# A change to a kernel

A Trainium2 kernel in Tile. Each change is traced through the code before it is run; then its result is given, and at the end why.

## The inputs

From the reference program:

~~~python
D_MODEL = 1024
BATCH = 1
SEQ = 1024
DEPTH = 1
CONV_CH = D_MODEL
CONV_WIDTH = 31
RET_HEADS = 4
RET_QK_DIM = 256
RET_V_DIM = 512
RET_QK = RET_HEADS * RET_QK_DIM
RET_V = RET_HEADS * RET_V_DIM
RET_CHUNK = 128
ROPE_BASE = 10000.0
NORM_EPS = 1e-6
LN_EPS = 1e-5
SPLIT_SIZES = (
    CONV_CH,
    CONV_CH,
    CONV_CH,
    RET_QK,
    RET_QK,
    RET_V,
    RET_V,
    D_MODEL,
    D_MODEL,
)
IN_COLS = int(sum(SPLIT_SIZES))
SPLIT_POINTS = tuple(int(s) for s in np.cumsum(SPLIT_SIZES)[:-1])
kernel_name = "hybrid_conformer_conv_retention_gated_block"
_first_inputs = setup_inputs
_narrow_inputs = setup_inputs
~~~

The reference program's inputs, by name, type and shape:

~~~text
x: float32 [1, 1024, 1024]
norm_gain: float32 [1, 1024]
w_in: float32 [1, 1024, 11264]
conv_dw_w: float32 [1, 31, 1024]
conv_dw_b: float32 [1, 1024]
conv_ln_g: float32 [1, 1024]
conv_ln_b: float32 [1, 1024]
w_conv_proj: float32 [1, 1024, 1024]
ret_gn_g: float32 [1, 2048]
w_ret_proj: float32 [1, 2048, 1024]
w_out: float32 [1, 1024, 1024]
final_gain: float32 [1024]
~~~

## The kernel

This version passes the check below.

~~~python
from collections import deque
from contextlib import ExitStack
import concourse.bass as bass
import concourse.tile as tile
from concourse import mybir
from concourse._compat import with_exitstack
F32 = mybir.dt.float32
F32R = mybir.dt.float32r
AF = mybir.ActivationFunctionType
ALU = mybir.AluOpType
S, D, P = 1024, 1024, 128
T = 512
NK = D // P
NC = T // P
H = 4
DK, DV = 256, 512
TAPS = 31
HALO = TAPS - 1
NORM_EPS, LN_EPS = 1e-6, 1e-5
GAMMA = [1.0 - 2.0 ** (-5 - h) for h in range(H)]
GC = [g ** P for g in GAMMA]
N_U = 33
N_R = 7
N_V = 4
N_T = 8
N_SMALL = 8 * TAPS + 8 * 4 + 16 + H + 4
W_LIVE = 6
SPLIT_AHEAD = 4
SLOT, TAP, FILL = 2.72, 1.28, 1.04
class Group:
    def __init__(self, emit, weights=(), frees=0, cost=5.1, limit=W_LIVE):
        self.emit, self.weights, self.frees, self.cost, self.limit = emit, list(weights), frees, cost, limit
@with_exitstack
def hybrid_block_kernel(
    ctx: ExitStack,
    tc: tile.TileContext,
    a: dict,
    out: bass.AP,
):
    nc = tc.nc
    sb = ctx.enter_context(tc.tile_pool(name="sb", bufs=1))
    pp = ctx.enter_context(tc.tile_pool(name="pp", bufs=8, space=bass.MemoryType.PSUM))
    dr = ctx.enter_context(tc.tile_pool(name="dr", bufs=1, space=bass.MemoryType.DRAM))
    count = [0]
    def nm(s):
        count[0] += 1
        return f"{s}_{count[0]}"
    def U(s, dt=F32, shape=(P, 1024)):
        return sb.tile(list(shape), dt, tag="U", bufs=N_U, name=nm(s))
    def R(s, shape=(P, 1024)):
        return sb.tile(list(shape), F32, tag="R", bufs=N_R, name=nm(s))
    def V(s, shape, dt=F32R):
        return sb.tile(list(shape), dt, tag="V", bufs=N_V, name=nm(s))
    def small_t(s, shape=(P, T), dt=F32):
        return sb.tile(list(shape), dt, tag="t", bufs=N_T, name=nm(s))
    def tiny(s, n, bufs=4):
        return sb.tile([P, 16], F32, tag=s, bufs=bufs, name=nm(s))[:, :n]
    def bank(tag="pt"):
        return pp.tile([P, T], F32, tag=tag, bufs=4 if tag == "pt" else 2, name=nm("ps"))
    def const(s, shape, dt=F32):
        return sb.tile(list(shape), dt, name=s)
    def scratch(s, shape):
        return dr.tile(list(shape), F32, name=s)
    small = const("small", [P, N_SMALL])
    ident = const("ident", [P, P])
    dmask = const("dmask", [P, H, P])
    ones = const("ones", [P, P])
    invd = const("invd", [P, P])
    neg_half = const("neg_half", [P, 16])
    cw = small[:, 0:248].rearrange("p (c k) -> p c k", k=TAPS)
    cb_ = small[:, 248:256]
    ln_g = small[:, 256:264]
    ln_b = small[:, 264:272]
    n_g = small[:, 272:280]
    gn_g = small[:, 280:296]
    zeta = small[:, 296:300]
    gn_eps = small[:, 300:304]
    q_d = [scratch(f"q_d{h}", (2, P, S)) for h in range(H)]
    k_d = [scratch(f"k_d{h}", (2, P, S)) for h in range(H)]
    v_d = [scratch(f"v_d{i}", (2, P, S)) for i in range(2 * H)]
    rg_d = [scratch(f"rg_d{i}", (2, P, S)) for i in range(2 * H)]
    ga_d = [scratch(f"ga_d{i}", (2, P, S)) for i in range(4)]
    gb_d = [scratch(f"gb_d{i}", (2, P, S)) for i in range(4)]
    ag_d = [scratch(f"ag_d{i}", (2, P, S)) for i in range(4)]
    co_d = [scratch(f"co_d{i}", (P, S)) for i in range(NK)]
    cd_d = [scratch(f"cd_d{i}", (P, S)) for i in range(NK)]
    u_d = [scratch(f"u_d{i}", (2, P, S)) for i in range(4)]
    state_d = [scratch(f"state_d{h}", (P, 2, T)) for h in range(H)]
    def mm(ps, l, r, start, stop, onto=False):
        nc.tensor.matmul(ps, lhsT=l, rhs=r, start=start, stop=stop, skip_group_check=onto)
    def mm3(ps, l_hi, l_lo, r_hi, r_lo, start, stop, onto=False):
        mm(ps, l_hi, r_hi, start, False, onto)
        mm(ps, l_hi, r_lo, False, False, onto)
        mm(ps, l_lo, r_hi, False, stop, onto)
    def bcast_rows(r4, dst):
        dg = small_t("dg", (P, NC, P))
        for c in range(NC):
            nc.vector.tensor_scalar(dg[:, c, :], ident, r4[:, c:c + 1], None, ALU.mult)
        ps = bank()
        mm(ps, ones, dg.rearrange("p c i -> p (c i)"), True, True)
        nc.scalar.copy(dst, ps)
    def rsqrt(var, eps, n, r=None):
        s = tiny("rs", n)
        nc.vector.tensor_scalar(s, var, eps, None, ALU.add)
        if r is None:
            r = tiny("rr", n)
        nc.gpsimd.tensor_tensor(r, s, neg_half[:, :n], ALU.pow)
        return r
    taps = deque()
    zrow = small_t("zrow", (P, T), F32R)
    nc.gpsimd.memset(zrow.bitcast(F32), 0.0)
    nc.gpsimd.memset(ones, 1.0)
    nc.gpsimd.memset(invd, 1.0 / D)
    nc.gpsimd.memset(neg_half, -0.5)
    for tag in ("pa", "pa", "pb", "pb"):
        mm(bank(tag), zrow[:, :P], zrow, True, True)
    hop = {}
    class Pair:
        def __init__(self, n1, n2, use):
            self.n1, self.n2, self.use = n1, n2, use
            self.first = self.early = False
        def load(self):
            self.N = R("N")
            w = a[self.n1[0]][self.n1[1]]
            for sl in (slice(0, T), slice(T, 2 * T)) if self.first else (slice(0, 2 * T),):
                nc.sync.dma_start(self.N[:, sl], w[:, sl])
        def load_xy(self):
            self.X, self.Y = R("X"), R("Y")
            w = a[self.n2[0]][self.n2[1]]
            nc.sync.dma_start(self.X[:, T:], w[:, :T])
            nc.sync.dma_start(self.Y[:, :T], w[:, T:])
        def prep(self):
            N = self.N
            self.op = {}
            def split(x, names, eng):
                n = len(names)
                hi, lo = U("wh", F32R, (P, n, T)), U("wl", F32R, (P, n, T))
                x = x.rearrange("p (n t) -> p n t", t=T)
                for i in range(n) if self.first else (slice(0, n),):
                    nc.scalar.copy(hi[:, i], x[:, i])
                    eng.tensor_tensor(lo[:, i], x[:, i], hi[:, i].bitcast(F32), ALU.subtract)
                for i, o in enumerate(names):
                    self.op[o] = hi[:, i, :], lo[:, i, :]
            def n_split():
                split(N, ["A11", "A12"], nc.vector)
            def s1():
                X, Y = self.X, self.Y
                nc.vector.tensor_tensor(X[:, :T], X[:, T:], Y[:, :T], ALU.add)
                w = U("ws", F32R, (P, 2, T))
                nc.scalar.copy(w[:, 0, :], X[:, :T])
                nc.vector.tensor_tensor(w[:, 1, :], X[:, :T], w[:, 0, :].bitcast(F32), ALU.subtract)
                self.op["S1"] = w[:, 0, :], w[:, 1, :]
            def g2():
                self.G = U("G")
                nc.vector.tensor_tensor(self.G.rearrange("p (n t) -> p n t", t=T),
                                        self.X.rearrange("p (n t) -> p n t", t=T),
                                        N[:, :T].unsqueeze(1).broadcast_to([P, 2, T]), ALU.subtract)
                self.X = None
            def g2_split():
                split(self.G, ["S2", "S3"], nc.vector)
            def s4():
                nc.vector.tensor_tensor(self.Y[:, T:], N[:, T:], self.G[:, :T], ALU.subtract)
                self.N = self.G = None
            def y_split():
                split(self.Y, ["A22", "S4"], nc.vector)
                self.Y = None
            return [(n_split, 1.22), (s1, 1.38), (g2, 1.22), (g2_split, 1.22), (s4, 0.69), (y_split, 1.22)]
        def run(self):
            pa, px = bank(), bank()
            def product(ps, w, h, seeded):
                wh, wl = self.op.pop(w)
                for k in range(4):
                    sl = slice(k * P, (k + 1) * P)
                    hh, hl = hop[h][k]
                    mm3(ps, wh[:, sl], wl[:, sl], hh, hl, k == 0 and not seeded, k == 3, seeded)
            def p2():
                product(pb, "A12", "B21", True)
                self.use.c(0, 0, pb)
            product(pa, "A11", "B11", False)
            pb = bank("pa")
            nc.scalar.copy(pb, pa)
            yield 0.0
            if self.early:
                p2()
                yield 0.0
            s5 = small_t("s5")
            product(px, "S1", "T1", False)
            nc.scalar.copy(s5, px)
            yield 0.0
            product(pa, "S2", "T2", True)
            pd = bank("pb")
            nc.vector.tensor_tensor(pd, pa, s5, ALU.add)
            yield 0.69
            if not self.early:
                p2()
                yield self.use.cost[0]
            product(pa, "S3", "T3", True)
            nc.scalar.copy(px, pa)
            nc.vector.tensor_tensor(s5, pa, s5, ALU.add)
            yield 0.69
            product(pd, "S4", "B22", True)
            self.use.c(0, 1, pd)
            self.use.c(1, 1, s5)
            yield self.use.cost[1]
            product(px, "A22", "T4", True)
            self.use.c(1, 0, px)
            yield self.use.cost[2]
    def flat(o):
        return o.rearrange("p h t -> p (h t)")
    class Plain:
        cost = 0.0, 0.0, 0.0
        def __init__(self, func, dst):
            self.func, self.dst = func, dst
        def c(self, d, hf, x):
            o = small_t("o") if self.func is not None or d + hf < 2 else x
            if self.func is not None:
                nc.scalar.activation(o, x, self.func)
            elif d + hf < 2:
                nc.scalar.copy(o, x)
            nc.sync.dma_start(self.dst[d][:, hf * T:(hf + 1) * T], o)
    class Rope:
        cost = 1.4, 4.0, 3.0
        def __init__(self, dst):
            self.dst = dst
            self.st = {}
        def c(self, d, hf, x):
            cos, sin = cs[hf][:, 0, :], cs[hf][:, 1, :]
            st = self.st.setdefault(hf, {})
            same, other = small_t("rs"), small_t("ro")
            nc.vector.tensor_tensor(same, x, cos, ALU.mult)
            nc.vector.tensor_tensor(other, x, sin, ALU.mult)
            st[d] = same, other
            if len(st) == 2:
                (ac, as_), (bc, bs) = st[0], st[1]
                nc.gpsimd.tensor_tensor(ac, ac, bs, ALU.subtract)
                nc.gpsimd.tensor_tensor(bc, bc, as_, ALU.add)
                for i, o in enumerate((ac, bc)):
                    nc.sync.dma_start(self.dst[i][:, hf * T:(hf + 1) * T], o)
    ln = {}
    class Conv:
        cost = 0.0, 0.69, 0.69
        def __init__(self, cb):
            self.cb = cb
            self.g = {}
        def c(self, d, hf, x):
            cb = self.cb
            if d == 0:
                self.g[hf] = small_t("sg")
                nc.scalar.activation(self.g[hf], x, AF.Sigmoid)
                if hf == 0:
                    self.u = sb.tile([P, 1088], F32, tag="u", bufs=2, name=nm("u"))
                    nc.gpsimd.memset(self.u[:, :HALO], 0.0)
                return
            u = self.u
            nc.vector.tensor_tensor(u[:, HALO + hf * T:HALO + (hf + 1) * T], x, self.g[hf], ALU.mult)
            if hf == 1:
                return
            box = []
            def first():
                box.append(U("cv"))
                nc.vector.tensor_scalar(box[0], u[:, 0:S], cw[:, cb, 0:1], cb_[:, cb:cb + 1], ALU.mult, ALU.add)
            def tap(k):
                def go():
                    o = box[0]
                    nc.vector.scalar_tensor_tensor(o, u[:, k:k + S], cw[:, cb, k:k + 1], o, ALU.mult, ALU.add)
                    if k == TAPS - 1:
                        nc.sync.dma_start(co_d[cb], o)
                        if cb == 0:
                            ln["acc"] = U("acc")
                            nc.scalar.copy(ln["acc"], o)
                        else:
                            nc.vector.tensor_tensor(ln["acc"], ln["acc"], o, ALU.add)
                        box.clear()
                return go
            taps.append((first, TAP))
            taps.extend((tap(k), TAP if k < TAPS - 1 else 2 * TAP) for k in range(1, TAPS))
    def layer_norm():
        steps = []
        def mean():
            ln["mu"] = U("mu")
            for hf in range(2):
                sl = slice(hf * T, (hf + 1) * T)
                ps = bank()
                mm(ps, invd, ln["acc"][:, sl], True, True)
                nc.scalar.copy(ln["mu"][:, sl], ps)
            ln["acc"] = None
        def load(cb, src):
            def go():
                ln["d", cb] = U("d")
                nc.sync.dma_start(ln["d", cb], src[cb])
                if src is cd_d:
                    ln["ag", cb] = U("ag")
                    nc.sync.dma_start(ln["ag", cb], ag_d[cb // 2][cb % 2])
            return go
        def center(cb):
            def go():
                d = ln.pop(("d", cb))
                nc.vector.tensor_tensor(d, d, ln["mu"], ALU.subtract)
                nc.sync.dma_start(cd_d[cb], d)
                if cb == 0:
                    ln["acc"] = U("acc")
                    nc.scalar.activation(ln["acc"], d, AF.Square)
                else:
                    q = U("q")
                    nc.scalar.activation(q, d, AF.Square)
                    nc.vector.tensor_tensor(ln["acc"], ln["acc"], q, ALU.add)
            return go
        def var():
            ps = bank()
            for c in range(2 * NC):
                mm(ps[:, c:c + 1], ln["acc"][:, c * P:(c + 1) * P], invd[:, 0:1], True, True)
            ln["r"] = rsqrt(ps[:, :2 * NC], LN_EPS, 2 * NC)
            ln["acc"] = None
        def rows():
            ln["rb"] = ln["mu"]
            for hf in range(2):
                bcast_rows(ln["r"][:, hf * NC:(hf + 1) * NC], ln["rb"][:, hf * T:(hf + 1) * T])
        def apply(cb):
            def go():
                d, ag = ln.pop(("d", cb)), ln.pop(("ag", cb))
                nc.vector.tensor_tensor(d, d, ln["rb"], ALU.mult)
                nc.scalar.activation(d, d, AF.Silu, bias=ln_b[:, cb:cb + 1], scale=ln_g[:, cb:cb + 1])
                nc.vector.tensor_tensor(d, d, ag, ALU.mult)
                nc.sync.dma_start(u_d[cb // 2][cb % 2], d)
            return go
        def step(f, cost=0.0):
            steps.append((f, cost))
        step(load(0, co_d))
        step(load(1, co_d))
        step(mean)
        for cb in range(NK):
            if cb + 2 < NK:
                step(load(cb + 2, co_d))
            step(center(cb), 2.5)
        step(load(0, cd_d))
        step(load(1, cd_d))
        step(var, 0.2)
        step(rows, 1.8)
        for cb in range(NK):
            if cb + 2 < NK:
                step(load(cb + 2, cd_d))
            step(apply(cb), 2.5)
        return steps
    def silu(name, n, dst):
        return Pair((name, 2 * n), (name, 2 * n + 1), Plain(AF.Silu, dst[n]))
    vs = [Pair(("w_v", 2 * i), ("w_v", 2 * i + 1), Plain(None, v_d[i])) for i in range(2 * H)]
    cvs = [Pair(("w_glu", cb), ("w_val", cb), Conv(cb)) for cb in range(NK)]
    ks = [Pair(("w_k", 2 * h), ("w_k", 2 * h + 1), Rope(k_d[h])) for h in range(H)]
    qs = [Pair(("w_q", 2 * h), ("w_q", 2 * h + 1), Rope(q_d[h])) for h in range(H)]
    rgs = [silu("w_rg", i, rg_d) for i in range(2 * H)]
    ags = [silu("w_ag", i, ag_d) for i in range(4)]
    gates = [Pair((n, 2 * i), (n, 2 * i + 1), Plain(AF.Sigmoid, d[i]))
             for n, d in (("w_ga", ga_d), ("w_gb", gb_d)) for i in range(4)]
    others = rgs + gates
    rest = []
    for kq, v in zip([p for x in zip(ks, qs) for p in x], vs[2:] + others[:2]):
        rest += [v, kq]
    rest += ags + others[2:]
    pairs = vs[:2] + [cvs[0]]
    cv = cvs[1:]
    for i, p in enumerate(rest):
        pairs.append(p)
        if i % 3 == 2 and cv:
            pairs.append(cv.pop(0))
    pairs[0].early = pairs[1].early = True
    pairs[0].first = True
    xt = [[None] * 4 for _ in range(2)]
    def load_x(hf, j):
        xt[hf][j] = U("x", F32, (P, 2, T))
        nc.sync.dma_start(flat(xt[hf][j]), a["xT"][hf, j])
    v_left = [N_V]
    def h_split(name, xs):
        out = []
        for x in xs:
            if v_left[0] > 0:
                v_left[0] -= 1
                t = V("h", (P, 2, 2, T))
                hi, lo = t[:, 0], t[:, 1]
            else:
                hi, lo = U("h", F32R, (P, 2, T)), U("h", F32R, (P, 2, T))
            nc.scalar.copy(hi, x)
            nc.vector.tensor_tensor(lo, x, hi.bitcast(F32), ALU.subtract)
            out += [(hi[:, k, :], lo[:, k, :]) for k in range(2)]
        hop[name] = out
    r_row = {}
    def row_stats(hf):
        ps = bank()
        q = [U("sq", F32, (P, 2, T)) for _ in range(4)]
        for j in range(4):
            nc.scalar.activation(q[j], xt[hf][j], AF.Square, scale=D ** -0.5)
            if j % 2 == 1:
                nc.vector.tensor_tensor(q[j], q[j], q[j - 1], ALU.add)
        if hf == 0:
            nc.vector.tensor_tensor(q[3], q[3], q[1], ALU.add)
            nc.vector.tensor_tensor(q[3][:, 0, :], q[3][:, 0, :], q[3][:, 1, :], ALU.add)
            todo = [q[3][:, 0, :]]
        else:
            todo = [q[j][:, k, :] for j in (1, 3) for k in range(2)]
        for n, t in enumerate(todo):
            for c in range(NC):
                mm(ps[:, c:c + 1], t[:, c * P:(c + 1) * P], ones[:, 0:1], n == 0 and c == 0, n == len(todo) - 1, True)
        r4 = rsqrt(ps[:, :NC], NORM_EPS, NC)
        dg = small_t("dg", (P, NC, P))
        for c in range(NC):
            last = nc.vector.tensor_scalar(dg[:, c, :], ident, r4[:, c:c + 1], None, ALU.mult)
        r_row[hf] = bank()
        mm(r_row[hf], ones, dg.rearrange("p c i -> p (c i)"), True, True)
        return last.ins
    def normed(hf, js):
        for j in js:
            for k in range(2):
                x = xt[hf][j][:, k, :]
                nc.vector.scalar_tensor_tensor(x, x, n_g[:, 2 * j + k:2 * j + k + 1], r_row[hf], ALU.mult, ALU.mult)
    def sums(dst, x, y):
        for j in range(2):
            nc.vector.tensor_tensor(dst[j], x[j], y[j], ALU.subtract)
    for j in range(4):
        load_x(0, j)
    nc.sync.dma_start(small, a["small"])
    nc.sync.dma_start(ident, a["ident"])
    pairs[0].load()
    for j in range(4):
        load_x(1, j)
    pairs[0].load_xy()
    pairs[1].load()
    pairs[1].load_xy()
    b11, b21, b12, b22 = xt[0][:2], xt[0][2:], xt[1][:2], xt[1][2:]
    prep0, prep1 = pairs[0].prep(), pairs[1].prep()
    run0, run1 = pairs[0].run(), pairs[1].run()
    def both():
        next(run0)
        next(run1)
    with tc.issue_after(row_stats(0)):
        prep0[0][0]()
        normed(0, (0, 1))
        h_split("B11", b11)
        row_stats(1)
        prep1[0][0]()
        normed(0, (2, 3))
        h_split("B21", b21)
        prep0[1][0]()
        prep1[1][0]()
    both()
    normed(1, (0, 1))
    sums(b11, b12, b11)
    h_split("T1", b11)
    both()
    prep0[2][0]()
    prep0[3][0]()
    normed(1, (2, 3))
    sums(b11, b22, b11)
    h_split("T2", b11)
    both()
    prep1[2][0]()
    prep1[3][0]()
    sums(b12, b12, b22)
    h_split("T3", b12)
    both()
    prep0[4][0]()
    prep0[5][0]()
    prep1[4][0]()
    prep1[5][0]()
    h_split("B22", b22)
    both()
    pairs[2].load()
    pairs[2].load_xy()
    sums(b21, b21, b11)
    h_split("T4", b21)
    both()
    prep = pairs[2].prep()
    for f, _ in prep[:4]:
        f()
    both()
    cs = [U("cs", F32, (P, 2, T)) for _ in range(2)]
    for i in range(2):
        nc.sync.dma_start(cs[i], a["cs"][i])
    nc.sync.dma_start(dmask, a["dmask"])
    pairs[3].load()
    class Weights:
        def __init__(self):
            self.seq, self.raw, self.ready, self.live = [], deque(), deque(), 0
            self.n_load = self.n_split = 0
        def load(self):
            name, idx, g = self.seq[self.n_load]
            t = R("raw")
            nc.sync.dma_start(t, a[name][idx])
            self.raw.append(t)
            self.n_load += 1
        def split(self):
            if not self.raw:
                self.load()
            name, idx, g = self.seq[self.n_split]
            t = self.raw.popleft()
            hi, lo = U("w", F32R), U("w", F32R)
            if g is None:
                nc.scalar.copy(hi, t)
                nc.vector.tensor_tensor(lo, t, hi.bitcast(F32), ALU.subtract)
            else:
                nc.scalar.activation(hi, t, AF.Copy, scale=g)
                nc.vector.scalar_tensor_tensor(lo, t, g, hi.bitcast(F32), ALU.mult, ALU.subtract)
            self.ready.append((hi, lo))
            self.n_split += 1
            self.live += 1
    ws = Weights()
    groups = []
    def add(emit, weights=(), frees=0, cost=5.1, limit=W_LIVE):
        groups.append(Group(emit, weights, frees, cost, limit))
    def two(s, src, hf):
        t = U(s, F32, (P, 2, T))
        nc.sync.dma_start(t, src[:, :, hf * T:(hf + 1) * T].rearrange("d p t -> p d t"))
        return t
    class Head:
        def __init__(self, hf, h, half):
            self.hf, self.h, self.half = hf, h, half
            self.phl = None
            self.o, self.rg = {}, {}
        def load(self):
            hf, h = self.hf, self.h
            self.k, self.q = two("k", k_d[h], hf), two("q", q_d[h], hf)
            self.vT = [two("vT", v_d[2 * h + i], hf) for i in range(2)]
        def load_rg(self, cc):
            hf, h = self.hf, self.h
            t = self.rg[cc] = U("rg", F32, (P, 2, 4, P))
            for i in range(2):
                for c in range(2):
                    tok = slice(hf * T + (2 * cc + c) * P, hf * T + (2 * cc + c + 1) * P)
                    nc.sync.dma_start(t[:, c, 2 * i:2 * i + 2, :],
                                      rg_d[2 * h + i][:, :, tok].rearrange("e p i -> p e i"))
        def keys(self):
            h, q, k = self.h, self.q, self.k
            ps = bank()
            for c in range(NC):
                sl = slice(c * P, (c + 1) * P)
                for d in range(2):
                    mm(ps[:, sl], k[:, d, sl], q[:, d, sl], d == 0, d == 1)
            s = small_t("s", (P, NC, P))
            nc.vector.tensor_tensor(s, ps.rearrange("p (c i) -> p c i", i=P),
                                    dmask[:, h:h + 1, :].broadcast_to([P, NC, P]), ALU.mult)
            self.shl = U("shl", F32R, (P, 2, T))
            sf = s.rearrange("p c i -> p (c i)")
            nc.scalar.copy(self.shl[:, 0, :], sf)
            nc.vector.tensor_tensor(self.shl[:, 1, :], sf, self.shl[:, 0, :].bitcast(F32), ALU.subtract)
            self.kt = []
            z = zeta[:, h:h + 1]
            for cp in range(2):
                ps = bank()
                for c2 in range(2):
                    c = 2 * cp + c2
                    for d in range(2):
                        nc.tensor.transpose(ps[:, (2 * c2 + d) * P:(2 * c2 + d + 1) * P],
                                            k[:, d, c * P:(c + 1) * P], ident)
                t = U("kt", F32R, (P, 2, T))
                nc.scalar.activation(t[:, 0, :], ps, AF.Copy, scale=z)
                nc.vector.scalar_tensor_tensor(t[:, 1, :], ps, z, t[:, 0, :].bitcast(F32), ALU.mult, ALU.subtract)
                self.kt.append(t)
            self.qh, self.ql = U("qhl", F32R, (P, 2, T)), U("qhl", F32R, (P, 2, T))
            nc.scalar.copy(self.qh, q)
            nc.vector.tensor_tensor(self.ql, q, self.qh.bitcast(F32), ALU.subtract)
            self.q = self.k = None
            self.v = {}
        def values(self, c0):
            for c in range(c0, c0 + 2):
                ps = bank()
                for e in range(4):
                    nc.tensor.transpose(ps[:, e * P:(e + 1) * P], self.vT[e // 2][:, e % 2, c * P:(c + 1) * P], ident)
                v = U("v", F32R, (P, 2, T))
                nc.scalar.copy(v[:, 0, :], ps)
                nc.vector.tensor_tensor(v[:, 1, :], ps, v[:, 0, :].bitcast(F32), ALU.subtract)
                self.v[c] = v
            if c0 == 2:
                self.vT = None
        def load_state(self):
            self.p0 = U("p", F32, (P, 2, T))
            nc.sync.dma_start(self.p0, state_d[self.h])
            hi, lo = U("phl", F32R, (P, 2, T)), U("phl", F32R, (P, 2, T))
            nc.scalar.copy(hi, self.p0)
            nc.vector.tensor_tensor(lo, self.p0, hi.bitcast(F32), ALU.subtract)
            self.phl = hi, lo
        def inner_cross(self, c):
            sl = slice(c * P, (c + 1) * P)
            ps = self.po = bank()
            cross = self.phl is not None
            v = self.v[c]
            mm3(ps, self.shl[:, 0, sl], self.shl[:, 1, sl], v[:, 0, :], v[:, 1, :], True, not cross)
            if cross:
                for d in range(2):
                    mm3(ps, self.qh[:, d, sl], self.ql[:, d, sl], self.phl[0][:, d, :], self.phl[1][:, d, :], False, d == 1)
            self.phl = None
            stats = tiny("bs", 6, 2)
            nc.vector.bn_stats(stats, ps)
            self.ag = tiny("ba", 2, 2)
            nc.vector.bn_aggr(self.ag, stats)
            self.r = rsqrt(self.ag[:, 1:2], gn_eps[:, self.h:self.h + 1], 1)
        def normalise(self, c):
            self.o[c] = small_t("o")
            nc.vector.tensor_scalar(self.o[c], self.po, self.ag[:, 0:1], self.r, ALU.subtract, ALU.mult)
            self.po = None
        def decay(self, c):
            if self.hf == 1 and c == 0:
                self.p = [bank("pa") for _ in range(2)]
                for d in range(2):
                    nc.scalar.activation(self.p[d], self.p0[:, d, :], AF.Copy, scale=GC[self.h])
                self.p0 = None
            elif c > 0 and not self.last(c):
                for d in range(2):
                    nc.scalar.activation(self.p[d], self.p[d], AF.Copy, scale=GC[self.h])
        def last(self, c):
            return self.hf == 1 and c == NC - 1
        def kv(self, c):
            v = self.v.pop(c)
            if self.last(c):
                self.p = None
                return
            if self.hf == 0 and c == 0:
                self.p = [bank("pa") for _ in range(2)]
            first = self.hf == 0 and c == 0
            t = self.kt[c // 2]
            for d in range(2):
                sl = slice((2 * (c % 2) + d) * P, (2 * (c % 2) + d + 1) * P)
                mm3(self.p[d], t[:, 0, sl], t[:, 1, sl], v[:, 0, :], v[:, 1, :], first, True, True)
            if c % 2 == 1:
                self.kt[c // 2] = None
            if c < NC - 1:
                hi, lo = U("phl", F32R, (P, 2, T)), U("phl", F32R, (P, 2, T))
                for d in range(2):
                    nc.scalar.copy(hi[:, d, :], self.p[d])
                for d in range(2):
                    nc.vector.tensor_tensor(lo[:, d, :], self.p[d], hi[:, d, :].bitcast(F32), ALU.subtract)
                self.phl = hi, lo
            else:
                t = U("p", F32, (P, 2, T))
                for d in range(2):
                    nc.scalar.copy(t[:, d, :], self.p[d])
                nc.sync.dma_start(state_d[self.h], t)
                self.p = None
        def o_trans(self, c):
            o = self.o.pop(c)
            ps = bank()
            for e in range(4):
                nc.tensor.transpose(ps[:, e * P:(e + 1) * P], o[:, e * P:(e + 1) * P], ident)
            if c == 0:
                self.half.oT[self.h] = [V("oT", (P, 4, T)) for _ in range(2)]
            hi, lo = [t[:, :, c * P:(c + 1) * P] for t in self.half.oT[self.h]]
            p3 = ps.rearrange("p (e i) -> p e i", i=P)
            g = self.rg[c // 2][:, c % 2]
            nc.vector.tensor_tensor(g, p3, g, ALU.mult)
            nc.scalar.copy(hi, g)
            nc.vector.tensor_tensor(lo, g, hi.bitcast(F32), ALU.subtract)
        def main(self, c):
            if c % 2 == 0:
                self.load_rg(c // 2)
            self.inner_cross(c)
            if self.hf == 1 and c == 0:
                self.decay(c)
            self.kv(c)
            self.normalise(c)
    class Half:
        def __init__(self, hf):
            self.hf = hf
            self.oT, self.gb = {}, {}
            self.yb, self.ya, self.m, self.res, self.ss = [None] * 4, [None] * 4, [None] * 4, [], []
        def ret_proj(self, h):
            st = {}
            def part(db):
                def go(w):
                    if db == 0:
                        st["w"] = w
                    if h == H - 1 and db % 2 == 0:
                        self.gb[db // 2] = two("gb", gb_d[db // 2], self.hf)
                    ps = bank("pb")
                    hi, lo = self.oT[h]
                    for e in range(4):
                        sl = slice(db * P, (db + 1) * P)
                        mm3(ps, st["w"][e][0][:, sl], st["w"][e][1][:, sl], hi[:, e, :], lo[:, e, :], e == 0, e == 3)
                    if h == 0 and db % 2 == 0:
                        self.yb[db // 2] = U("yb", F32, (P, 2, T))
                    y = self.yb[db // 2][:, db % 2, :]
                    if h == 0:
                        nc.scalar.copy(y, ps)
                    else:
                        nc.vector.tensor_tensor(y, ps, y, ALU.add)
                    if db == NK - 1:
                        del self.oT[h]
                        st.clear()
                    if h == H - 1 and db % 2 == 1:
                        self.merge(db // 2)
                return go
            def adder(db):
                return lambda: add(
                    part(db), [("w_ret", 4 * h + e, gn_g[:, 4 * h + e:4 * h + e + 1]) for e in range(4)] if db == 0 else [],
                    4 if db == 7 else 0, cost=2.6)
            return [adder(db) for db in range(8)]
        def load_u(self, w):
            self.u2 = []
            for j in range(4):
                t = two("u", u_d[j], self.hf)
                hi, lo = U("u2", F32R, (P, 2, T)), U("u2", F32R, (P, 2, T))
                nc.scalar.copy(hi, t)
                nc.vector.tensor_tensor(lo, t, hi.bitcast(F32), ALU.subtract)
                self.u2.append((hi, lo))
        def conv_proj(self, db):
            def go(w):
                if db % 2 == 0:
                    self.gat = two("ga", ga_d[db // 2], self.hf)
                ps = bank("pb")
                wh, wl = w[0]
                for k in range(NK):
                    sl = slice(k * P, (k + 1) * P)
                    hi, lo = self.u2[k // 2]
                    mm3(ps, wh[:, sl], wl[:, sl], hi[:, k % 2, :], lo[:, k % 2, :], k == 0, k == NK - 1)
                g = self.gat[:, db % 2, :]
                nc.vector.tensor_tensor(g, ps, g, ALU.mult)
                if db % 2 == 1:
                    self.ya[db // 2] = self.gat
                if db == NK - 1:
                    self.u2 = self.gat = None
            return lambda: add(go, [("w_conv", db, None)], 1)
        def merge(self, j):
            y = self.yb[j]
            nc.vector.tensor_tensor(y, y, self.gb.pop(j), ALU.mult)
            nc.vector.tensor_tensor(y, y, self.ya[j], ALU.add)
            hi, lo = U("m", F32R, (P, 2, T)), U("m", F32R, (P, 2, T))
            nc.scalar.copy(hi, y)
            nc.vector.tensor_tensor(lo, y, hi.bitcast(F32), ALU.subtract)
            self.m[j] = hi, lo
            self.yb[j] = self.ya[j] = None
        def out_proj(self, eh, c):
            hf = self.hf
            def go(w):
                if c == 0:
                    self.wo = w
                if eh == 0 and c == 0:
                    self.fg = U("fg")
                    nc.sync.dma_start(self.fg, a["fg"])
                if eh == 0:
                    x = U("res")
                    nc.sync.dma_start(x, a["x"][hf, c])
                    self.res.append(x)
                ps = bank("pb")
                tok = slice(c * P, (c + 1) * P)
                for k in range(NK):
                    sl = slice((k % 2) * T, (k % 2 + 1) * T)
                    wh, wl = self.wo[k // 2]
                    hi, lo = self.m[k // 2]
                    mm3(ps, hi[:, k % 2, tok], lo[:, k % 2, tok], wh[:, sl], wl[:, sl], k == 0, k == NK - 1)
                if eh == 0:
                    self.ss.append(tiny("ss", 2, NC + 1))
                r = self.res[c][:, eh * T:(eh + 1) * T]
                nc.vector.tensor_tensor(r, ps, r, ALU.add)
                junk = small_t("junk")
                ss = self.ss[c]
                nc.scalar.activation(junk, r, AF.Square, scale=D ** -0.5, accum_out=ss[:, eh:eh + 1])
                if eh == 1:
                    r = self.res[c]
                    var = tiny("var", 1, 2)
                    nc.vector.scalar_tensor_tensor(var, ss[:, 0:1], NORM_EPS, ss[:, 1:2], ALU.add, ALU.add)
                    rr = tiny("rv", 1, 2)
                    nc.gpsimd.tensor_tensor(rr, var, neg_half[:, 0:1], ALU.pow)
                    tok = slice(hf * T + c * P, hf * T + (c + 1) * P)
                    for i in range(2):
                        sl = slice(i * T, (i + 1) * T)
                        nc.vector.scalar_tensor_tensor(r[:, sl], r[:, sl], rr, self.fg[:, sl], ALU.mult, ALU.mult)
                        (nc.sync if i == 0 else nc.scalar).dma_start(out[tok, sl], r[:, sl])
                    self.res[c] = None
                    if c == NC - 1:
                        self.m = self.fg = None
                if c == NC - 1:
                    self.wo = None
            return lambda: add(go, [("w_out", 4 * eh + kp, None) for kp in range(4)] if c == 0 else [],
                               4 if c == NC - 1 else 0)
    halves = [Half(0), Half(1)]
    heads = [Head(hf, h, halves[hf]) for hf in range(2) for h in range(H)]
    def free(f):
        add(lambda w: f(), cost=0)
    conv = [[hv.conv_proj(db) for db in range(NK)] for hv in halves]
    ret = [[hv.ret_proj(h) for h in range(H)] for hv in halves]
    outp = [[hv.out_proj(eh, c) for eh in range(2) for c in range(NC)] for hv in halves]
    plan = {}
    for c in range(NC):
        plan[0, c] = conv[0][2 * c:2 * c + 2]
        for h in range(1, H):
            plan[h, c] = ret[0][h - 1][2 * c:2 * c + 2]
        plan[H, c] = ret[0][H - 1][4 * c:4 * c + 4] if c < 2 else outp[0][2 * c - 4:2 * c - 2]
        plan[H + 1, c] = outp[0][4 + 2 * c:6 + 2 * c] if c < 2 else ret[1][0][4 * c - 8:4 * c - 4]
        plan[H + 2, c] = ret[1][1][2 * c:2 * c + 2] + conv[1][c:c + 1]
        plan[H + 3, c] = ret[1][2][2 * c:2 * c + 2] + conv[1][NC + c:NC + c + 1]
    ahead = {(1, 4): [heads[0].load]}
    left = 0.0
    steps = deque(prep[4:])
    for i in range(2, len(pairs)):
        p = pairs[i]
        nxt = pairs[i + 1] if i + 1 < len(pairs) else None
        for n, cost in enumerate(p.run()):
            if nxt and n == 0:
                nxt.load_xy()
            if n == 3 and i + 2 < len(pairs):
                pairs[i + 2].load()
            if nxt and n == 2:
                steps.extend(nxt.prep())
            left = min(left + SLOT * FILL - cost, 4.0)
            if steps:
                f, cost = steps.popleft()
                f()
                left -= cost
            while taps and left >= taps[0][1]:
                f, cost = taps.popleft()
                f()
                left -= cost
            for f in ahead.get((len(pairs) - i, n), []):
                f()
        if isinstance(p.use, Conv) and p.use.cb == NK - 1:
            taps.extend(layer_norm())
        if p is qs[-1]:
            cs = None
    heads[0].keys()
    while taps:
        taps.popleft()[0]()
    heads[0].values(0)
    heads[0].values(2)
    halves[0].load_u(None)
    late = None
    for i, hd in enumerate(heads):
        nxt = heads[i + 1] if i + 1 < len(heads) else None
        for c in range(NC):
            todo = list(plan[i, c])
            if i == 5 and c == 3:
                free(lambda: halves[1].load_u(None))
            add(lambda w, hd=hd, c=c: hd.main(c), cost=3.4)
            if late:
                free(late)
            late = lambda hd=hd, c=c: hd.o_trans(c)
            todo.pop(0)()
            if c + 1 < NC:
                free(lambda hd=hd, c=c: hd.decay(c + 1))
            if nxt:
                free([nxt.load, nxt.keys, lambda n=nxt: n.values(0), lambda n=nxt: n.values(2)][c])
                if c == 3 and nxt.hf == 1:
                    free(nxt.load_state)
            for f in todo:
                f()
    free(late)
    for f in ret[1][H - 1] + outp[1]:
        f()
    for g in groups:
        ws.seq += g.weights
    need = 0
    for n, g in enumerate(groups):
        need += len(g.weights)
        while ws.n_split < need:
            ws.split()
        while g.cost and ws.n_split < len(ws.seq) and ws.live < g.limit and ws.n_split < need + SPLIT_AHEAD:
            ws.split()
        while g.cost and ws.n_load < len(ws.seq) and ws.n_load < ws.n_split + 4:
            ws.load()
        mine = [ws.ready.popleft() for _ in g.weights]
        g.emit(mine)
        ws.live -= g.frees
def _layout(inputs):
    import numpy as np
    f = np.float32
    x = np.ascontiguousarray(inputs["x"], dtype=f).reshape(S, D)
    w_in = np.ascontiguousarray(inputs["w_in"], dtype=f).reshape(D, 11264)
    def c_tiles(w):
        n = w.shape[1] // P
        return np.ascontiguousarray(w.reshape(NK, P, n, P).transpose(2, 1, 0, 3)).reshape(n, P, 1024)
    def t_tiles(w):
        n = w.shape[1] // T
        t = w.reshape(4, 2, P, n, T).transpose(3, 0, 2, 1, 4)
        return np.ascontiguousarray(t).reshape(4 * n, P, 1024)
    def cols(lo, n):
        return w_in[:, lo:lo + n]
    def rows(v):
        return np.asarray(v, dtype=f).reshape(-1, P).T
    r = {}
    r["w_val"], r["w_glu"], r["w_ag"] = (c_tiles(cols(i * 1024, 1024)) for i in range(3))
    r["w_q"], r["w_k"] = c_tiles(cols(3072, 1024)), c_tiles(cols(4096, 1024))
    r["w_v"], r["w_rg"] = c_tiles(cols(5120, 2048)), c_tiles(cols(7168, 2048))
    r["w_ga"], r["w_gb"] = c_tiles(cols(9216, 1024)), c_tiles(cols(10240, 1024))
    r["w_conv"] = c_tiles(np.asarray(inputs["w_conv_proj"], dtype=f).reshape(D, D))
    r["w_ret"] = np.ascontiguousarray(np.asarray(inputs["w_ret_proj"], dtype=f).reshape(16, P, 1024))
    r["w_out"] = t_tiles(np.asarray(inputs["w_out"], dtype=f).reshape(D, D))
    r["x"] = x.reshape(2, NC, P, D)
    r["xT"] = np.ascontiguousarray(x.reshape(2, T, 4, 2, P).transpose(0, 2, 4, 3, 1)).reshape(2, 4, P, 1024)
    cw = np.asarray(inputs["conv_dw_w"], dtype=f).reshape(TAPS, NK, P).transpose(2, 1, 0).reshape(P, NK * TAPS)
    i = np.arange(P, dtype=np.float64)
    zeta = np.stack([g ** (P - 1 - i) / 16.0 for g in GAMMA], axis=1).astype(f)
    gn_eps = np.stack([LN_EPS * g ** (-2.0 * (i + 1)) for g in GAMMA], axis=1).astype(f)
    r["small"] = np.ascontiguousarray(np.concatenate(
        [cw] + [rows(inputs[n]) for n in ("conv_dw_b", "conv_ln_g", "conv_ln_b", "norm_gain", "ret_gn_g")] + [zeta, gn_eps],
        axis=1))
    r["fg"] = np.ascontiguousarray(np.broadcast_to(np.asarray(inputs["final_gain"], dtype=f).reshape(1, D), (P, D)))
    pos = np.arange(S, dtype=f)
    freq = np.power(f(10000.0), -(np.arange(0, DK, 2, dtype=f) / f(DK))).astype(f)
    ang = (pos[None, :] * freq[:, None]).astype(f).astype(np.float64)
    cs = np.stack([np.cos(ang), np.sin(ang)], axis=1).astype(f)
    r["cs"] = np.ascontiguousarray(cs.reshape(P, 2, 2, T).transpose(2, 0, 1, 3))
    gap = i[None, :] - i[:, None]
    r["dmask"] = np.ascontiguousarray(np.stack(
        [np.where(gap >= 0, g ** -(i[:, None] + 1) / 16.0, 0.0) for g in GAMMA], axis=1).astype(f))
    r["ident"] = np.eye(P, dtype=f)
    return r
def kernel(**inputs):
    import numpy as np
    import concourse.bacc as bacc
    from concourse.bass_utils import run_bass_kernel_spmd
    arrays = _layout(inputs)
    nc = bacc.Bacc("TRN2", target_bir_lowering=False, num_devices=1, dynamic_dma_scratch_size=1024)
    aps = {n: nc.dram_tensor(n, v.shape, mybir.dt.from_np(v.dtype), kind="ExternalInput").ap() for n, v in arrays.items()}
    out = nc.dram_tensor("out", (S, D), F32, kind="ExternalOutput").ap()
    with tile.TileContext(nc) as tc:
        hybrid_block_kernel(tc, aps, out)
    res = run_bass_kernel_spmd(nc, [arrays], core_ids=[0])
    return np.asarray(res.results[0]["out"]).reshape(1, S, D)
~~~

## The check

Each version is built for the chip and then run in the instruction-level simulator with its race detector on. The run must end, and the outputs must be finite and agree with the reference within bounds. A version can fail by a data race, a semaphore race, a deadlock, NaN or inf, wrong values, a read of memory that it has not written, or a refusal by the build. The simulator fills memory that was never written with NaN and refuses most reads of bytes that still belong to an earlier tile. Tile gives a tile its slot at its first write; tiles of one tag take their slots in the order in which the code first writes them, while other ready work may be reordered; a deadlock over slots is found when the kernel is built. The race detector takes semaphore waits and drains, with what follows from them, as order. Queue order serves between TensorE's matmuls and transposes, except in the row-tile case below; on another engine it does not order a compute instruction's write after an earlier compute instruction's read, whatever the distance. It also counts as data races, when nothing orders them, two engines on one PSUM bank and 32-partition quadrant, reads included; two matmuls from different row tiles of one tiling mode into one bank and quadrant; and two Pool instructions in which different Q7 cores both read or both write the same 16 partitions, the cores being counted from each operand's start partition. A wait on an engine's compute instruction covers its earlier compute instructions. Most reads of SBUF or PSUM bytes last written under another tensor's name are refused, padding included.

## Change 1, to the kernel above

~~~diff
--- before.py
+++ after.py
@@ -24,7 +24,7 @@
 N_V = 4
 N_T = 8
 N_SMALL = 8 * TAPS + 8 * 4 + 16 + H + 4
-W_LIVE = 6
+W_LIVE = 7
 SPLIT_AHEAD = 4
 SLOT, TAP, FILL = 2.72, 1.28, 1.04
 class Group:
@@ -826,10 +826,12 @@
             if i == 5 and c == 3:
                 free(lambda: halves[1].load_u(None))
             add(lambda w, hd=hd, c=c: hd.main(c), cost=3.4)
-            if late:
+            if late and c == 0:
+                free(late)
+            todo.pop(0)()
+            if late and c > 0:
                 free(late)
             late = lambda hd=hd, c=c: hd.o_trans(c)
-            todo.pop(0)()
             if c + 1 < NC:
                 free(lambda hd=hd, c=c: hd.decay(c + 1))
             if nxt:
~~~

### Trace

1. The hunks.
 - Hunk 1: `W_LIVE = 6` becomes 7. It is the default `limit` of every group, so it sets how many split weights (two "U" tiles each, `N_U = 33`) may be held at once.
 - Hunk 2: for c > 0 the `late` group (`o_trans(c-1)`) is added after `todo.pop(0)()`. At c == 0 it stays before. It touches a "pt" bank, the "V" `oT` tiles and the last reads of `rg`.

2. Hunk 2, completeness of `oT`. Does any projection read `oT` before `o_trans(3)` has filled it? The first `ret_proj` reader sits in the next head's c=0 (head 5's c=2 for the second half's head 0). `if late and c == 0: free(late)` still precedes `todo.pop(0)()` there. Closed.

3. Hunk 2, slots. `rg[0]` is now read after the first todo of c=2. `o_trans` takes only "pt" and "V" tiles, so it may run ahead of a blocked "U" write. It adds no "U" dependence of its own.

4. Hunk 1, trips. The loop splits while `ws.live < g.limit and ws.n_split < need + SPLIT_AHEAD`.
 - Head 0's conv groups: need 1, n_split 5, live 5, then 4 after the free. The limit is not reached.
 - After the eighth conv: need 8, n_split 12, live 4, namely the four `w_ret` tiles of h=0.
 - Head 1, c=0, `part(0)`: need 12. Before, live stopped at 6 (n_split 14). Now it reaches 7 (n_split 15).
 - No weight is released until db=7, whose `4 if db == 7 else 0` falls in (1,3). Weights thus hold 14 "U" slots rather than 12 through (1,0) to (1,3).

5. Does this fit in 33 at main(2) of head 1? The "U" write order there is: `yb0`, the next head's `k`, `q`, `vT` (c=0); `phl`, `yb1`, `shl`, `kt` x2, `qhl` x2 (c=1); then `rg[1]` and `phl` hi and lo in main(2). Held as kv(2) writes its `phl`:
 - weights 14;
 - `ya` 4, kept for `merge` in h=3;
 - `yb` 2;
 - next head: `vT` 2, `shl` 1, `kt` 2, `qh`/`ql` 2, together 7;
 - current head: `kt[1]`, `qh`, `ql`, `v[3]`, together 4, plus `shl` 1;
 - `rg[1]` 1.
 That is 33, and two more are needed: 35. With 12 weight slots the sum is 31 + 2 = 33, exactly `N_U`. This agrees with the version that passes.

6. Can reordered work free two of them?
 - The four current weights need db=7. `y` for db=4 is `U("yb", ...)`, first written after this `phl`. db4 and db5 then hold both "pb" banks, so db6 and db7 cannot start. The three early weights wait for head 1's own `oT`. No release.
 - `ya` and `yb` wait for much later groups.
 - Current `qh`/`ql` are read in `inner_cross(3)` against `self.phl`, the very tile that waits. `kt[1]` and `v[3]` wait for kv(3), whose bank must first pass `decay(3)`, a write after the `lo` subtract reads `self.p[d]`. No release.
 - Current `shl`: the first `mm3` of `inner_cross(3)` needs only `shl` and `v`, so it can run early. One slot comes free.
 - `rg[1]` needs `o_trans(3)`, hence `inner_cross(3)`. No release.
 - `rg[0]` and the older `phl` are already counted as free.

7. Could `vT` go early, since its last readers are transposes into PSUM? There are four "pt" banks. `values(0)` holds two, as its `U("v", ...)` copies come after the blocked `phl`. `inner_cross(3)` holds a third, unfinished without `phl`. `o_trans(2)` passes through the fourth, then c=2 of `values(2)` takes it. The transposes for c=3 find no bank, and both `vT` tiles are read by them. `vT` stays. The next head's `shl`, `kt` and `qhl` belong to head 2, whose banks and `v` come later still.

8. So 32 slots are truly pinned after the early `shl` release. `hi` takes the 33rd and `lo` has none. The cycle is: `lo` waits for a slot; the slots wait for db7, `inner_cross(3)` and kv(3); those wait for `yb2` or `phl`, behind `lo` in the tag's order.

9. Other places, briefly. No new operand, engine or shape appears. The added early splits read the same `raw` tiles through the same calls. Tile still derives the semaphores and bank dependencies, and `o_trans` keeps its bank tag. Neither hunk changes arithmetic. No race or wrong-value path is found.

10. Weighing: the moved `late` group looks harmless. The raised `W_LIVE` takes two slots from a pool filled to exactly 33 in head 1, and the dependence cycle rests on tag order rather than timing. The forecast is a slot deadlock, found when the kernel is built, before any value is computed.

Verdict before the run: it deadlocks (chance of passing: 7 in 100).

### Result

The version deadlocked.

~~~text
DeadlockException: Deadlock detected!
Tile raw_1257_7629 (needed by I-7630, InstDMACopy from kernel.py::486) is waiting for a slot of tag 'R' of pool 'sb' (bufs=7); all of that tag's slots are held by raw_1149_7158, raw_1169_7239, raw_1170_7241, raw_1171_7243, raw_1236_7570, raw_1255_7625, raw_1256_7627.
Tile ps_1226_7513 (needed by I-7514, InstMatmult from kernel.py::90) is waiting for a slot of tag 'pb' of pool 'pp' (bufs=2); all of that tag's slots are held by ps_1211_7428, ps_1218_7469.
Tile phl_1209_7421 (needed by I-7424, InstTensorTensor from kernel.py::628) is waiting for a slot of tag 'U' of pool 'sb' (bufs=33); all of that tag's slots are held by ga_1068_6723, ga_1089_6831, ga_1119_6980, ga_1140_7102, kt_1100_6898, kt_1196_7362, kt_1198_7370, phl_1208_7420, qhl_1101_6901, qhl_1102_6902, qhl_1199_7373, qhl_1200_7374, rg_1202_7391, shl_1194_7354, vT_1176_7266, vT_1177_7268, v_1146_7151, w_1116_6974, w_1117_6975, w_1126_7034, w_1127_7035, w_1137_7096, w_1138_7097, w_1147_7154, w_1148_7155, w_1163_7227, w_1164_7228, w_1165_7231, w_1166_7232, w_1167_7235, w_1168_7236, yb_117 [cut]
Tile ps_1231_7544 (needed by I-7545, InstMatmult from kernel.py::565) is waiting for a slot of tag 'pt' of pool 'pp' (bufs=4); all of that tag's slots are held by ps_1214_7453, ps_1216_7461, ps_1219_7483, ps_1229_7536.
If the tiles on a line above must be live at the same time, raise bufs= for their tag or give some of them another tag.
  line 912, in kernel: with tile.TileContext(nc) as tc:
~~~

## Trying a fix

Steps 5 to 8 found this: `phl_1209` is the `lo` without a "U" slot. The holders show fourteen `w` tiles and `phl_1208`; the list is cut at `yb_117`. The set-off line is `W_LIVE = 7`. The heads need limit 6; only the tail has room for 7.

~~~diff
--- before.py
+++ after.py
@@ -841,4 +841,6 @@
             for f in todo:
                 f()
+    for g in groups:
+        g.limit = W_LIVE - 1
     free(late)
     for f in ret[1][H - 1] + outp[1]:
~~~

Every group queued with the heads splits to 6 again, so head 1 needs 31 + 2 = 33 slots. The moved `o_trans` takes no "U" slot. The tail keeps 7: 14 weight slots, `ya` 4 and `yb` 4 at its start, later 14 plus `m` 8, `fg` 1 and `res` 4, that is 27. The risk is that moving `late` alters a tight schedule in the heads; its tags differ from the projection's "U" and "pb", so this weighs little. Chance of passing: 90 in 100.

The patched version passed the check.

The run confirms that the build ends and the outputs agree; the patched version was not run on a chip. The patch cures the fault and keeps the moved `late` group, but gives up the seventh split weight throughout the heads. "only the tail has room for 7" is too strong: step 4 shows head 0's conv groups never reach the limit, and the build with 7 stopped over head 1, so it does not show whether heads 2 to 7 have room for 7. Hunk 1 was not run alone.

## Why change 1 failed

The deciding rule comes from the check's text: tiles of one tag are first written in code order, so no release can help if it waits on the tile that lacks a slot or on one later in that order. When every release that could help waits so, the cycle is found at build. Before the change, the limit of 6 kept two more "U" slots for `hi` and `lo` of `kv(2)`. The patch restores that limit for the groups queued up to the last head.

On a chip. The build stops while the instructions are being ordered, so no program exists and nothing reaches a chip.

The trace in hindsight. The forecast was right. Steps 4 to 8 decided it, and the message also bears out the early release of `shl`: the one `shl` listed is likely the next head's. The count of `yb` tiles stays likely, as the list is cut. The patched version passes with the moved `late` group in place, which supports steps 2 and 3 together with the limit of 6 in the heads; it does not test that hunk alone.

To carry over. When a look-ahead limit is raised, multiply each extra item by its tiles and count every tile of that tag alive until the item's release, at the fullest point. If the sum exceeds the slots, look for releases that wait neither on the tile that lacks a slot nor on one first written after it under the same tag. It deadlocks when these are too few, not merely because some release waits so.
